# A change to a kernel

A Trainium2 kernel in raw Bass. Each change is traced through the code before it is run; then its result is given, and at the end why.

## The inputs

From the reference program:

~~~python
D_MODEL = 1024
BATCH = 1
SEQ = 256
DEPTH = 2
DEC_BATCH = 8
DEC_SEQ = 4
PAST_LEN = 2048
PAGE_SIZE = 128
N_GDN_HEADS = 4
GDN_HEAD_DIM = 128
GDN_WIDTH = N_GDN_HEADS * GDN_HEAD_DIM
GDN_CONV_WIDTH = 4
GDN_CHUNK = 64
CONF_WIDTH = D_MODEL - GDN_WIDTH
CONF_GROUPS = 4
CONF_KERNEL = 31
D_FF_DENSE = 2816
N_EXPERTS = 8
TOP_K = 2
D_FF_EXPERT = 3584
MOE_BLOCK = 128
N_DENSE_LAYERS = (DEPTH + 1) // 2
N_MOE_LAYERS = DEPTH // 2
N_MOD = 6
RMS_EPS = 1e-6
LN_EPS = 1e-5
QKV_WIDTH = 3 * GDN_WIDTH
IN_WIDTH = QKV_WIDTH + GDN_WIDTH + 2 * N_GDN_HEADS + 2 * CONF_WIDTH
kernel_name = "hybrid_gdn_conformer_adaln_moe_step"
~~~

The reference program's inputs, by name, type and shape:

~~~text
x_prompt: float32 [1, 256, 1024]
x_sample: float32 [8, 4, 1024]
c_prompt: float32 [1, 1024]
c_sample: float32 [8, 1024]
state_gdn: float32 [2, 8, 4, 128, 128]
state_gdn_conv: float32 [2, 8, 3, 1536]
state_conf_conv: float32 [2, 8, 30, 512]
w_ada: float32 [2, 1024, 6144]
b_ada: float32 [2, 6144]
g_norm1: float32 [2, 1024]
g_norm2: float32 [2, 1024]
w_in: float32 [2, 1024, 3080]
w_gdn_conv: float32 [2, 4, 1536]
a_log: float32 [2, 4]
dt_bias: float32 [2, 4]
g_gdn_out: float32 [2, 128]
w_conf_dw: float32 [2, 31, 512]
b_conf_dw: float32 [2, 512]
g_conf_ln: float32 [2, 512]
b_conf_ln: float32 [2, 512]
w_out: float32 [2, 1024, 1024]
w_ff_gate: float32 [1, 1024, 2816]
w_ff_up: float32 [1, 1024, 2816]
w_ff_down: float32 [1, 2816, 1024]
w_router: float32 [1, 1024, 8]
b_router: float32 [1, 8]
w_exp_gate: float32 [1, 8, 1024, 3584]
w_exp_up: float32 [1, 8, 1024, 3584]
w_exp_down: float32 [1, 8, 3584, 1024]
g_final: float32 [1024]
~~~

## The kernel

This version passes the check below. Parts that the changes do not touch are left out, as marked.

~~~python
from contextlib import ExitStack
import numpy as np
import concourse.bass as bass
from concourse import mybir
F32 = mybir.dt.float32
F32R = mybir.dt.float32r
I32 = mybir.dt.int32
ACT = mybir.ActivationFunctionType
ALU = mybir.AluOpType
AX = mybir.AxisListType
P = 128
D = 1024
KD = D // P
DEPTH = 2
TP, NB, TD = 256, 8, 4
TS = NB * TD
T = TP + TS
NC_ = 1 + NB
# ... lines 19 to 23 left out
MODS = 6
FT = 2816 // P
NE = 8
FC = 3584 // 512
# ... lines 28 to 32 left out
UNIT = 2048
# ... lines 34 to 52 stand in the diff
_conf = [[COL_U + c * P, COL_G + c * P] for c in range(CT)]
# ... lines 54 to 63 left out
def expert_units():
    order = []
# ... lines 66 to 71 left out
    at, out = 0, {}
# ... lines 73 to 77 left out
for _l in range(DEPTH):
# ... lines 79 to 82 left out
PCOL, NPAR = columns(_sizes)
LEVELS = [2, 4, 8, 16, 32, 64]
CCOL, NCONST = columns(
# ... lines 86 to 90 left out
def constants():
    c = np.zeros((P, NCONST), np.float32)
    def put(name, a):
        lo, _ = CCOL[name]
        c[:a.shape[0], lo:lo + a.shape[1]] = a
# ... lines 96 to 103 left out
    for s in LEVELS:
        put(f"mt{s}", low(s).T)
    put("before", i < j)
    put("iota", np.broadcast_to(j, (P, P)))
    same = (i // TD == j // TD) & (i < TS) & (j < TS)
# ... lines 109 to 115 stand in the diff
    put("one", np.ones((P, 1)))
    put("ipart", i)
    put("valid", i < TS)
    put("rank", np.broadcast_to(NE - np.tile(np.arange(NE), 3)[None, :], (P, 3 * NE)))
    put("eye8", np.eye(NE))
    return c
class Steps:
    def __init__(self, eng, sem, at=0, extra=None):
        self.eng, self.sem, self.n, self.extra = eng, sem, at, extra
# ... lines 125 to 128 left out
def later(value, it=None, per=0):
    return value if it is None else it * per + value
def program(nc, units, x_in, c_in, par_in, const_in, gdn_in, qst_in, cst_in,
            y_out, gdnp_out, gdns_out, qst_out, cst_out):
    ctx = ExitStack()
    with ctx:
        base = (nc.sbuf_base + 63) // 64 * 64
        room = nc.sbuf_usable_end - base - 64
        ctx.enter_context(nc.sbuf_tensor("arena", [P, room // 4], F32))
        cursor = [base]
        def at(name, offset, cols, dt=F32):
            return nc.alloc_sbuf_tensor_at(name, [P, cols], dt, offset=offset)
        def keep(name, cols, dt=F32):
            offset = cursor[0]
            cursor[0] = (offset + cols * 4 + 31) // 32 * 32
            assert cursor[0] <= base + room, (name, cursor[0] - base - room)
            return at(name, offset, cols, dt)
        raw = [keep(f"raw{i}", UNIT) for i in range(NRAW)]
        whi = [keep(f"whi{i}", UNIT, F32R) for i in range(NSPLIT)]
        wlo = [keep(f"wlo{i}", UNIT, F32R) for i in range(NSPLIT)]
        x = keep("x", KD * T)
        par = keep("par", NPAR)
        con = keep("con", NCONST)
# ... lines 152 to 158 stand in the diff
        posT = keep("posT", T)
        npass_i = keep("npass_i", 1, I32)
        r0 = cursor[0]
        h_hi = at("h_hi", r0, KD * T, F32R)
        h_lo = at("h_lo", r0 + 9216, KD * T, F32R)
# ... lines 164 to 170 stand in the diff
        yc = at("yc", r0 + 55296, CT * T)
# ... lines 172 to 181 left out
        S = at("S", r0 + 32768, H * P)
# ... lines 183 to 206 left out
        ps = ctx.enter_context(nc.psum_tensor("ps", [P, 8, 512], F32))
# ... lines 208 to 218 left out
        def pc(name, lo=0, n=None):
            a, b = PCOL[name]
            return par[:, a + lo:(b if n is None else a + lo + n)]
        def cc(name, rows=P, cols=None):
            a, b = CCOL[name]
            return con[0:rows, a:(b if cols is None else a + cols)]
# ... lines 225 to 232 left out
        mod3 = [m[:, :].rearrange("p (s k c) -> p s k c", s=MODS, k=KD) for m in mod]
        gain3 = [g[:, :].rearrange("p (k c) -> p k c", k=KD) for g in gain]
        sem = lambda name: ctx.enter_context(nc.semaphore(name))
# ... lines 236 to 242 stand in the diff
        tap_prompt, taps_ready, taps_summed = sem("tap_prompt"), sem("taps_ready"), sem("taps_summed")
        dve_step, act_step = sem("dve_step"), sem("act_step")
        cs_ready, cstat_ready, expa_ready = sem("cs_ready"), sem("cstat_ready"), sem("expa_ready")
        row_ready, modT_ready, mod_ready = sem("row_ready"), sem("modT_ready"), sem("mod_ready")
        x_ready, sq_ready, ss_ready, rstd_ready = sem("x_ready"), sem("sq_ready"), sem("ss_ready"), sem("rstd_ready")
        hf_ready, hhi_ready, hlo_ready = sem("hf_ready"), sem("hhi_ready"), sem("hlo_ready")
        pad_ready, ab_done, ab_copied, conv_done = sem("pad_ready"), sem("ab_done"), sem("ab_copied"), sem("conv_done")
        silu_done = sem("silu_done")
        pool_step, pconv_done, psilu_done = sem("pool_step"), sem("pconv_done"), sem("psilu_done")
        qsq_ready, qss_ready, qrs_ready, qn_ready = sem("qsq_ready"), sem("qss_ready"), sem("qrs_ready"), sem("qn_ready")
# ... lines 253 to 277 left out
        psel_ready, gx_done, gx_copied, gt_done, gw_done, hthi_ready, htlo_ready, ptsel_ready = (
            sem(n) for n in ("psel_ready", "gx_done", "gx_copied", "gt_done", "gw_done", "hthi_ready", "htlo_ready", "ptsel_ready"))
        eg_gate, eg_prod, eT_done, eahi_ready, ealo_ready = (
            sem(n) for n in ("eg_gate", "eg_prod", "eT_done", "eahi_ready", "ealo_ready"))
        yhi_ready, ylo_ready, scat_done, facc_added, pass_step = (
            sem(n) for n in ("yhi_ready", "ylo_ready", "scat_done", "facc_added", "pass_step"))
        tiles = {}
        uses, done = [0] * 4, [0]
        def place(key, bank, unit=None):
            if unit is None:
# ... lines 288 to 307 stand in the diff
        def _(sp):
# ... lines 309 to 316 stand in the diff
            for u in range(NRAW):
                load(u, u, first=True)
                if u == 1:
                    sp.dma_start(con[:, :], const_in).then_inc(con_loaded, 16)
# ... lines 321 to 331 stand in the diff
            with sp.Fori(0, n_pass) as p_:
                with sp.Fori(0, NE) as e_:
                    for k in range(PER_EXPERT):
# ... lines 335 to 337 left out
            sp.wait_ge(raw_in[U_MOE % NRAW], landed(U_MOE))
            sp.wait_ge(y_ready, 1)
            sp.dma_start(y_out[:, 0:KD * T // 2], hf[:, 0:KD * T // 2]).then_inc(y_sent, 16)
# ... lines 341 to 347 left out
        def _(pool):
# ... lines 349 to 429 left out
            pool.wait_ge(st_out, 64 * DEPTH)
# ... lines 431 to 438 left out
            pool.wait_ge(p_out, 16 * DEPTH)
# ... lines 440 to 450 stand in the diff
                return ps[0:rows, bank, 0:H * n].rearrange("p (h n) -> p h n", h=H)
            def wait_tile(key, it=None, per=0):
# ... lines 453 to 461 stand in the diff
            def norm(n):
                for d in range(KD):
                    act.wait_ge(x_ready, KD * (n - 1) + d + 1) if n else act.wait_ge(x_loaded, 16)
                    act.activation(kt(sqx[n])[:, d], x3[:, d], ACT.Square).then_inc(sq_ready, 1)
                act.wait_ge(ss_ready, n + 1)
                rsqrt(rstd[:, :], ps[:, 0 if n < 4 and n != 2 else 7, 0:T], 1.0 / D, "eps6", rstd_ready)
            def round_h(n):
                for half in range(2):
                    ks = slice(4 * half, 4 * half + 4)
                    act.wait_ge(hf_ready, 2 * n + half + 1)
                    act.activation(hi3[:, ks], hf3[:, ks], ACT.Copy).then_inc(hhi_ready, 1)
            def silu_tile(l, m):
# ... lines 474 to 479 left out
                act.activation(kt(qkv, QKV_T)[:, m, 0:TP], src[:, 0:TP], ACT.Silu)
                act.activation(seqs(kt(qkv, QKV_T)[:, m]),
                               src[:, QSAMP:QSAMP + NB * QSEG].rearrange("p (b s) -> p b s", s=QSEG)[:, :, 0:TD],
# ... lines 483 to 491 stand in the diff
                        if c:
                            ub, uu, _ = tiles[(("in", l), CONF_UNITS[c - 1], 0)]
                            act.wait_ge(bank_free[ub], uu + 1)
                        act.activation(sg[:, 0:T], ps[:, bank, 0:T], ACT.Sigmoid).then_inc(bank_free[bank], 1)
                    elif i < I_Z:
                        if i == I_QKV:
                            act.wait_ge(pads_in, 32 * (l + 1))
                        for s in range(2):
                            m = 2 * (i - I_QKV) + s
                            bank = wait_tile((("in", l), i, s))
                            act.activation(qp3[:, m, CW - 1:QSAMP], ps[:, bank, 0:TP], ACT.Copy)
                            act.activation(qp3[:, m, QSAMP:QPAD].rearrange("p (b s) -> p b s", s=QSEG)[:, :, CW - 1:QSEG],
                                           seqs(ps[:, bank]), ACT.Copy).then_inc(bank_free[bank], 1)
                    else:
                        for s in range(2):
                            bank = wait_tile((("in", l), i, s))
                            act.activation(kt(zs, H)[:, 2 * (i - I_Z) + s], ps[:, bank, 0:T], ACT.Silu)\
                                .then_inc(bank_free[bank], 1)
                    if i >= 4:
# ... lines 511 to 521 stand in the diff
            def block_start(l, b, blk_i, n):
# ... lines 523 to 566 left out
            def mixer(l):
# ... lines 568 to 630 left out
                act.activation(hi3[:, 4:8], kt(yc, CT), ACT.Copy).then_inc(mhi_ready, 1)
                square_out(l, 2, slice(TP, T))
                act.wait_ge(oss_ready, 2 * l + 2)
                rsqrt(kt(ors, H)[:, :, TP:T], ps[:, 0:8:2, 0:TS], 1.0 / P, "eps6", ors_ready)
# ... lines 635 to 670 stand in the diff
                act.wait_ge(bank_free[ub], later(uu, it, 3))
                act.activation(sg[:, (i % 2) * T:(i % 2) * T + T], ps[:, bank, 0:T], ACT.Silu).then_inc(bank_free[bank], 1)
                act.wait_ge(bank_free[ub], later(uu + 1, it, 3))
                dst = act_hi[:, i * T:(i + 1) * T] if it is None else act_hi[:, bass.ds(it * (6 * T) + i * T, T)]
                act.activation(dst, ctmp[:, (i % 2) * 316:(i % 2) * 316 + T], ACT.Copy).then_inc(ahi_ready, 1)
            act.wait_ge(st_out, 64)
            with act.Fori(0, N_UP // 6) as i:
                for c in range(6):
                    up(c, i)
# ... lines 680 to 692 stand in the diff
            act.activation(ex, lg, ACT.Exp).then_inc(lexp_ready, 1)
            for b in range(3):
                n = TS if b == 2 else P
                if b == 2:
                    act.wait_ge(pad_ready, DEPTH + 1)
                act.wait_ge(tokT_done, b + 1)
                act.activation(tok_hi[0:n, b * D:(b + 1) * D].rearrange("p (a n) -> p a n", a=2),
                               ps[0:n, 2 * b:2 * b + 2, :], ACT.Copy).then_inc(tok_hi_ready, 1)
            act.wait_ge(npass_ready, 1)
            n_pass = act.value_load(npass_i[0:1, 0:1], min_val=1, max_val=3)
            def gather(g, q, part, bank=7):
# ... lines 704 to 706 left out
                elif part < 4:
                    act.wait_ge(gt_done, g * 2 + part - 1)
                    act.activation(ht_hi[q][:, (part - 2) * 512:(part - 1) * 512], ps[:, bank, :], ACT.Copy).then_inc(hthi_ready, 1)
            with act.Fori(0, n_pass) as p_:
                for part in range(4):
                    gather(p_ * (NE + 1), 0, part, part)
                with act.Fori(0, NE // 2) as pair:
                    for q in range(2):
                        it = p_ * NE + pair * 2 + q
                        def round_hidden(c):
# ... lines 717 to 725 stand in the diff
                                if c:
                                    round_hidden(c - 1)
                            if (kind, c, half) == ("d", FC - 2, 1):
                                round_hidden(FC - 1)
# ... lines 730 to 745 stand in the diff
            def bank_heads(bank, rows, n):
                return ps[0:rows, bank, 0:H * n].rearrange("p (h n) -> p h n", h=H)
            def wait_tile(key, it=None, per=0):
# ... lines 749 to 763 stand in the diff
            def norm(n):
                l, shift = n // 2, mod3[n // 2][:, 3 * (n % 2)]
                if n:
                    dve.wait_ge(x_ready, KD * n)
                    dve.wait_ge(rstd_ready, n + 1)
# ... lines 769 to 775 stand in the diff
                    for k in range(4 * half, 4 * half + 4):
                        dve.tensor_scalar(hf3[:, k, 0:TP], sq3[:, k, 0:TP], gain3[n][:, k, 0:1], shift[:, k, 0:1],
                                          ALU.mult, ALU.add)
                    ks = slice(4 * half, 4 * half + 4)
                    sample = lambda t: t[:, ks, TP:T].rearrange("p k (b t) -> p k b t", t=TD)
                    step(dve.tensor_tensor(sample(hf3), sample(sq3), per_token(gain3[n][:, ks]), ALU.mult))
                    dve.tensor_tensor(sample(hf3), sample(hf3), per_token(shift[:, ks]), ALU.add).then_inc(hf_ready, 1)
                for half in range(2):
                    ks = slice(4 * half, 4 * half + 4)
                    dve.wait_ge(hhi_ready, 2 * n + half + 1)
                    dve.tensor_tensor(lo3[:, ks], hf3[:, ks], hi3[:, ks].bitcast(F32), ALU.subtract).then_inc(hlo_ready, 1)
# ... lines 787 to 804 left out
            def conv_tile(l, m):
                bank, use, _ = tiles[(("in", l), I_QKV + m // 2, m % 2)]
# ... lines 807 to 821 left out
                taps[0] += n
# ... lines 823 to 829 stand in the diff
                    v = i - (I_QKV + H + 1)
                    if 0 <= v < H:
                        conv_tile(l, CONV_POOL + v)
                    if i == 1:
                        copy_rates(l)
                    fill(l, taps_in(l, i))
                    if i in CONF_UNITS:
                        c = CONF_UNITS.index(i)
                        bank = wait_tile((("in", l), i, 0))
                        gb, gu, _ = tiles[(("in", l), i, 1)]
                        dve.wait_ge(bank_free[gb], gu + 1)
# ... lines 841 to 849 stand in the diff
# ... lines 850 to 1021 left out
            def add_gated(src, gate, d, read):
                tmp = stmp[d % 2].rearrange("p (b t) -> p b t", t=TD)
                step(dve.tensor_tensor(tmp, seqs(src), gate[:, d, 1:NC_].unsqueeze(2).to_broadcast([P, NB, TD]), ALU.mult))
                last = dve.scalar_tensor_tensor(x3[:, d, 0:TP], src[:, 0:TP], gate[:, d, 0:1], x3[:, d, 0:TP],
                                                ALU.mult, ALU.add)
# ... lines 1027 to 1053 stand in the diff
                    if i + 1 < H:
                        spread(l, i + 1)
# ... lines 1056 to 1062 stand in the diff
                dve.wait_ge(s, later(v, it, 6))
# ... lines 1064 to 1066 left out
                dve.wait_ge(ahi_ready, later(i + 1, it, 6))
                cols = slice(i * T, (i + 1) * T) if it is None else bass.ds(it * (6 * T) + i * T, T)
                dve.tensor_tensor(act_lo[:, cols], tmp, act_hi[:, cols].bitcast(F32), ALU.subtract).then_inc(alo_ready, 1)
            dve.wait_ge(st_out, 64)
            with dve.Fori(0, N_UP // 6) as i:
                for c in range(6):
                    up(c, i)
            for c in range(N_UP // 6 * 6, N_UP):
# ... lines 1075 to 1086 stand in the diff
            step(dve.memset(lg, 0.0))
# ... lines 1088 to 1095 left out
            dve.tensor_tensor(g3(lg), g3(lg), wide(m1), ALU.subtract).then_inc(lsub_ready, 1)
# ... lines 1097 to 1161 left out
            with dve.Fori(0, n_pass) as p_:
# ... lines 1163 to 1165 left out
                with dve.Fori(0, NE // 2) as pair:
                    for q in range(2):
                        it = p_ * NE + pair * 2 + q
                        g = p_ * (NE + 1) + pair * 2 + (q + 1)
                        def rest_hidden(c):
                            dve.wait_ge(eahi_ready, it * FC + c + 1)
# ... lines 1172 to 1183 stand in the diff
                                rest_hidden(FC - 1)
# ... lines 1185 to 1198 left out
            end = dve.snap(n_pass * (NE * KD))
# ... lines 1200 to 1207 left out
            dve.tensor_tensor(hf3, sq3, pc("gf").unsqueeze(2).to_broadcast([P, KD, T]), ALU.mult).then_inc(y_ready, 1)
        @block.tensor
        def _(pe):
            mm = pe.matmul
# ... lines 1212 to 1215 left out
            def three(out, w_hi, w_lo, x_hi, x_lo, start, stop):
# ... lines 1217 to 1237 stand in the diff
                    last = mm(ps[:, banks[i], 0:src3.shape[2]], cc("ones"), src3[:, i], start=True, stop=True)
                last.then_inc(done, 1)
            def norm(n):
                bank = 0 if n < 4 and n != 2 else 7
                if n % 2:
                    bank, use, _ = tiles[(("out", n // 2), 2, 0)]
                    pe.wait_ge(bank_free[bank], use + 1)
                for k in range(KD):
                    pe.wait_ge(sq_ready, KD * n + k + 1)
                    last = mm(ps[:, bank, 0:T], cc("ones"), kt(sqx[n])[:, k], start=(k == 0), stop=(k == KD - 1))
                last.then_inc(ss_ready, 1)
            def pair(phase, i, u, ready=None, it=None):
                pe.wait_ge(lo_split, later(u + 1, it, 6))
                for s in range(2):
                    bank, use, _ = tiles[(phase, i, s)]
                    if use:
                        pe.wait_ge(bank_free[bank], later(use, it, 3))
                    for k in range(KD):
                        if ready is not None and i == 0 and s == 0 and k % 4 == 0:
                            pe.wait_ge(ready[0], ready[1] + k // 4)
                        w = slice((s * KD + k) * P, (s * KD + k + 1) * P)
                        last = three(ps[:, bank, 0:T], whi[u % NSPLIT][:, w], wlo[u % NSPLIT][:, w], hi3[:, k], lo3[:, k],
                                     k == 0, k == KD - 1)
                    last.then_inc(unit_used if s else tile_done, 1)
# ... lines 1262 to 1317 left out
            def states_kq(l, h):
# ... lines 1319 to 1321 left out
                for b in range(NB):
                    cols = slice((h * NB + b) * 2 * TD, (h * NB + b + 1) * 2 * TD)
                    last = mm(ps[:, 4, cols], sst[h][:, b * P:(b + 1) * P], wq[:, cols], start=True, stop=True)
                if h == H - 1:
                    last.then_inc(swq_done, 1)
# ... lines 1327 to 1333 stand in the diff
                sums(kt(hf)[:, 4:8], 4, range(4, 8), qss_ready)
# ... lines 1335 to 1413 left out
                sums(kt(osq, H)[:, :, TP:T], H, range(0, 8, 2), oss_ready)
# ... lines 1415 to 1421 stand in the diff
                        bank, use, _ = tiles[(("out", l), i, s)]
                        if first:
# ... lines 1424 to 1431 left out
                        if not first:
                            last.then_inc(unit_used if s else tile_done, 1)
# ... lines 1434 to 1436 left out
                    for half in range(2):
# ... lines 1438 to 1451 stand in the diff
                for b in range(3):
                    n = TS if b == 2 else P
                    for k in range(KD):
# ... lines 1455 to 1484 stand in the diff
                if f == 0:
                    pe.wait_ge(bank_free[bank], use)
                w = slice((n % 16) * P, (n % 16 + 1) * P)
                cols = slice(f * T, (f + 1) * T)
                last = three(ps[:, bank, 0:T], whi[u % NSPLIT][:, w], wlo[u % NSPLIT][:, w], act_hi[:, cols], act_lo[:, cols],
                             f == 0, f == FT - 1)
                if n % 16 == 15:
                    last.then_inc(unit_used, 1)
# ... lines 1493 to 1502 stand in the diff
            pe.wait_ge(hf_ready, 8)
            pe.wait_ge(rstd_ready, 4)
            a, _ = PCOL["wr"]
# ... lines 1506 to 1561 left out
            with pe.Fori(0, n_pass) as p_:
                for part in range(5):
                    gather(p_ * (NE + 1), 0, part, part if part < 4 else 7)
                with pe.Fori(0, NE // 2) as pair:
                    for q in range(2):
# ... lines 1567 to 1574 left out
                        for k, (kind, c, half) in enumerate(expert_units()):
                            if (kind, half) == ("u", 0) and c:
# ... lines 1577 to 1583 stand in the diff
                                    pe.wait_ge(ealo_ready, it * FC + c + 1)
                                bank, a_hi, a_lo, first, end = 5 + half, at_hi, at_lo, c == 0, c == FC - 1
                                off = 0
                            else:
                                if c >= 2 and half == 0:
                                    pe.wait_ge(eg_gate if kind == "g" else eg_prod, it * FC + c - 1)
                                bank, first, end = (0 if kind == "g" else 2) + c % 2, half == 0, half == 1
# ... lines 1591 to 1632 left out
    pair = np.stack([w_gate[0].reshape(D, FT, P), w_up[0].reshape(D, FT, P)], 2).reshape(D, 2 * FT * P)
# ... lines 1634 to 1636 left out
    for k, (kind, c, half) in enumerate(expert_units()):
# ... lines 1638 to 1658 left out
    def put(name, a):
        lo, hi = PCOL[name]
        par[:, lo:hi] = a.reshape(P, hi - lo)
# ... lines 1662 to 1713 left out
~~~

## The check

Each version is built for the chip and then run in the instruction-level simulator with its race detector on. The run must end, and the outputs must be finite and agree with the reference within bounds. A version can fail by a data race, a semaphore race, a deadlock, NaN or inf, wrong values, a read of memory that it has not written, or a refusal by the build. The simulator fills memory that was never written with NaN and refuses most reads of bytes that still belong to an earlier tile. The race detector takes semaphore waits and drains, with what follows from them, as order. Queue order serves between TensorE's matmuls and transposes, except in the row-tile case below; on another engine it does not order a compute instruction's write after an earlier compute instruction's read, whatever the distance. It also counts as data races, when nothing orders them, two engines on one PSUM bank and 32-partition quadrant, reads included; two matmuls from different row tiles of one tiling mode into one bank and quadrant; and two Pool instructions in which different Q7 cores both read or both write the same 16 partitions, the cores being counted from each operand's start partition. A wait on an engine's compute instruction covers its earlier compute instructions. Most reads of SBUF or PSUM bytes last written under another tensor's name are refused, padding included.

## Change 1, to the kernel above

~~~diff
--- before.py
+++ after.py
@@ -34,19 +34,37 @@
 NRAW, NSPLIT, LEAD = 6, 3, 2
 N_ADA, N_IN, N_OUT, N_UP, N_DOWN = 24, 12, 4, FT, FT * KD // 16
 PER_EXPERT = FC * 6
-U_IN, U_OUT = [0, 0], [0, 0]
-U_IN[0] = N_ADA
-U_OUT[0] = U_IN[0] + N_IN + N_ADA
-U_UP = U_OUT[0] + N_OUT
-U_DOWN = U_UP + N_UP
-U_IN[1] = U_DOWN + N_DOWN
-U_OUT[1] = U_IN[1] + N_IN
-U_MOE = U_OUT[1] + N_OUT
+M_ADA = N_ADA // 2
+M_FIRST = 2 * KD // 4
+ADA_HEAD = [(0, m) for m in range(M_FIRST)]
+_rest = [(0, m) for m in range(M_FIRST, M_ADA)] + [(1, m) for m in range(M_FIRST)]
+ADA_BEHIND = [dict(zip(range(N_IN), _rest)),
+              dict(zip((0, 1, 3, 4, 6, 7, 9, 10), [(1, m) for m in range(M_FIRST, M_ADA)]))]
+SEQUENCE = [("ada", l, 2 * m + half) for l, m in ADA_HEAD for half in range(2)]
+for _l in range(DEPTH):
+    for _i in range(N_IN):
+        SEQUENCE.append(("in", _l, _i))
+        if _i in ADA_BEHIND[_l]:
+            SEQUENCE += [("ada", ADA_BEHIND[_l][_i][0], 2 * ADA_BEHIND[_l][_i][1] + half) for half in range(2)]
+    SEQUENCE += [("out", _l, _i) for _i in range(N_OUT)]
+    if _l == 0:
+        SEQUENCE += [("up", 0, _i) for _i in range(N_UP)] + [("down", 0, _i) for _i in range(N_DOWN)]
+PLACE = {key: u for u, key in enumerate(SEQUENCE)}
+U_OUT = [PLACE["out", l, 0] for l in range(DEPTH)]
+U_UP, U_DOWN, U_MOE = PLACE["up", 0, 0], PLACE["down", 0, 0], len(SEQUENCE)
 N_UNITS = U_MOE + NE * PER_EXPERT
+SPLIT_UNITS = [u for u, key in enumerate(SEQUENCE) if key[0] != "ada"]
+SPLIT_AT = {u: s for s, u in enumerate(SPLIT_UNITS)}
+ADA_AT = {u: n for n, u in enumerate(u for u, key in enumerate(SEQUENCE) if key[0] == "ada")}
+S_OUT, S_IN = [SPLIT_AT[u] for u in U_OUT], [SPLIT_AT[PLACE["in", l, 0]] for l in range(DEPTH)]
+S_UP, S_DOWN, S_MOE = SPLIT_AT[U_UP], SPLIT_AT[U_DOWN], len(SPLIT_UNITS)
+MOE_SHIFT = U_MOE - S_MOE
+def unit_of(s):
+    return SPLIT_UNITS[s] if s < S_MOE else s + MOE_SHIFT
 def in_unit(l, i):
-    return U_IN[l] + (3 * i if l == 0 else i)
+    return PLACE["in", l, i]
 def ada_unit_of(l, v):
-    return v if l == 0 else U_IN[0] + 3 * (v // 2) + 1 + v % 2
+    return PLACE["ada", l, v]
 COL_Z, COL_B, COL_U, COL_G = 1536, 2048, 2056, 2568
 I_QKV, I_Z = 2, 2 + QKV_T // 2
 CONF_UNITS = (0, 1, 10, 11)
@@ -109,7 +127,7 @@
     put("triS", same & (i <= j))
     put("afterS", same & (i > j))
     put("seqp", np.arange(TS)[:, None] // TD == np.arange(NB)[None, :])
-    put("comb", np.concatenate([np.eye(NC_), np.eye(NC_)]))
+    put("comb", np.concatenate([np.eye(P // 4, NC_)] * 4) * (i % (P // 4) < NC_))
     put("eps6", np.full((P, 1), 1e-6))
     put("eps5", np.full((P, 1), 1e-5))
     put("epsq", np.full((P, 1), P * 1e-6))
@@ -152,7 +170,7 @@
         mod = [keep(f"mod{l}", MODS * KD * NC_) for l in range(DEPTH)]
         gain = [keep(f"gain{i}", KD * NC_) for i in range(2 * DEPTH)]
         rstd = keep("rstd", T)
-        cstat = keep("cstat", KD * 2 * NC_, F32R)
+        cstat = keep("cstat", KD * P // 4)
         sg = keep("sg", 2 * T)
         ctmp = keep("ctmp", 2 * COLUMNS_IN)
         small = keep("small", 576)
@@ -164,7 +182,7 @@
         hf = at("hf", r0 + 18432, KD * T)
         sq = at("sq", r0 + 27648, KD * T)
         cs = at("cs", r0, KD * NC_)
-        modrow = [[at(f"modrow{l}_{i}", r0 + o + 2048 * i, 512) for i in range(3)] for l, o in enumerate((18432, 27648))]
+        modrow = [[at(f"modrow{t}_{i}", r0 + o + 2048 * i, 512) for i in range(3)] for t, o in enumerate((18432, 27648))]
         sqx = [at(f"sqx{n}", r0 + o, KD * T) for n, o in enumerate((9216, 18432, 0, 18432, 18432))]
         qkv = at("qkv", r0 + 36864, QKV_T * T)
         zs = at("zs", r0 + 50688, H * T)
@@ -236,7 +254,7 @@
         raw_in = [sem(f"raw_in{i}") for i in range(NRAW)]
         hi_split = sem("hi_split")
         lo_split = sem("lo_split")
-        unit_used = sem("unit_used")
+        unit_used, ada_used = sem("unit_used"), sem("ada_used")
         tile_done = sem("tile_done")
         bank_free = [sem(f"bank_free{i}") for i in range(4)]
         con_loaded, par_loaded, x_loaded, c_loaded = sem("con_loaded"), sem("par_loaded"), sem("x_loaded"), sem("c_loaded")
@@ -288,20 +306,23 @@
                 done[0] += 1
             tiles[key] = (bank, uses[bank], (tile_done, done[0]) if unit is None else (unit_used, unit + 1))
             uses[bank] += 1
-        def place_pairs(phase, unit_of, n):
+        def place_pairs(phase, first, n):
             for i in range(n):
                 place((phase, i, 0), 2 * (i % 2))
-                place((phase, i, 1), 2 * (i % 2) + 1, unit_of(i))
+                place((phase, i, 1), 2 * (i % 2) + 1, first + i)
         def place_down():
             for d in range(KD):
                 end = FT * (d + 1)
-                place(("down", d), d % 4, U_DOWN + end // 16 - 1 if end % 16 == 0 else None)
-        place_pairs(("in", 0), lambda i: in_unit(0, i), N_IN)
-        place_pairs(("out", 0), lambda i: U_OUT[0] + i, N_OUT)
-        place_pairs("up", lambda i: U_UP + i, N_UP)
+                place(("down", d), d % 4, S_DOWN + end // 16 - 1 if end % 16 == 0 else None)
+        place_pairs(("in", 0), S_IN[0], N_IN)
+        place_pairs(("out", 0), S_OUT[0], N_OUT)
+        place_pairs("up", S_UP, N_UP)
         place_down()
-        place_pairs(("in", 1), lambda i: in_unit(1, i), N_IN)
-        place_pairs(("out", 1), lambda i: U_OUT[1] + i, N_OUT)
+        place_pairs(("in", 1), S_IN[1], N_IN)
+        place_pairs(("out", 1), S_OUT[1], N_OUT)
+        order = [(l, m) for _, l, m in sorted((u, l, v // 2) for (kind, l, v), u in PLACE.items() if kind == "ada" and v % 2)]
+        PAIRS_DONE = {(l, second): 1 + max(n for n, (l_, m) in enumerate(order) if l_ == l and (m >= M_FIRST) == bool(second))
+                      for l in range(DEPTH) for second in range(2)}
         uses_at = {l: [tiles[(("in", l), N_IN - 2 + b // 2, b % 2)][1] + 1 for b in range(4)] for l in range(DEPTH)}
         block = ctx.enter_context(nc.Block())
         @block.sync
@@ -309,8 +330,11 @@
             sp.dma_start(cs[:, :], c_in).then_inc(c_loaded, 16)
             def load(u, index, it=None, per=0, first=False):
                 at_ = sp.snap(index * (P * UNIT)) if it is not None else index * (P * UNIT)
-                if not first:
-                    sp.wait_ge(lo_split, later(u - NRAW + 1, it, per))
+                before = u - NRAW
+                if not first and before in ADA_AT:
+                    sp.wait_ge(ada_used, ADA_AT[before] + 1)
+                elif not first:
+                    sp.wait_ge(lo_split, later(SPLIT_AT[before] + 1 if before < U_MOE else before - MOE_SHIFT + 1, it, per))
                 src = flat[bass.ds(at_, P * UNIT)].rearrange("(p n) -> p n", p=P)
                 sp.dma_start(raw[u % NRAW][:, :], src).then_inc(raw_in[u % NRAW], 16)
             flat = units.rearrange("u p n -> (u p n)")
@@ -321,11 +345,7 @@
                     sp.dma_start(x[:, :], x_in).then_inc(x_loaded, 16)
                 if u == 3:
                     sp.dma_start(par[:, :], par_in).then_inc(par_loaded, 16)
-            turns = U_MOE // NRAW - 1
-            with sp.Fori(0, turns) as i:
-                for u in range(NRAW, 2 * NRAW):
-                    load(u, i * NRAW + u, i, NRAW)
-            for u in range((turns + 1) * NRAW, U_MOE + NRAW):
+            for u in range(NRAW, U_MOE + NRAW):
                 load(u, u)
             sp.wait_ge(npass_ready, 1)
             n_pass = sp.value_load(npass_i[0:1, 0:1], min_val=1, max_val=3)
@@ -440,11 +460,12 @@
         @block.scalar
         def _(act):
             step = Steps(act, act_step)
-            def split_hi(u, it=None, per=0):
+            def split_hi(s, it=None, per=0):
+                u = unit_of(s)
                 act.wait_ge(raw_in[u % NRAW], later(16 * (u // NRAW + 1), it, per // NRAW * 16))
-                if u >= NSPLIT:
-                    act.wait_ge(unit_used, later(u - NSPLIT + 1, it, per))
-                act.activation(whi[u % NSPLIT][:, :], raw[u % NRAW][:, :], ACT.Copy).then_inc(hi_split, 1)
+                if s >= NSPLIT:
+                    act.wait_ge(unit_used, later(s - NSPLIT + 1, it, per))
+                act.activation(whi[s % NSPLIT][:, :], raw[u % NRAW][:, :], ACT.Copy).then_inc(hi_split, 1)
             def heads(t, rows, n):
                 return t[0:rows, 0:H * n].rearrange("p (h n) -> p h n", h=H)
             def bank_heads(bank, rows, n):
@@ -453,9 +474,10 @@
                 bank, use, (s, v) = tiles[key]
                 act.wait_ge(s, later(v, it, per))
                 return bank
-            def row_copy(l, j, bank, used, it=None):
-                act.wait_ge(unit_used, later(used, it, 6))
-                act.activation(modrow[l][j % 3][0:2 * NC_, :], ps[0:2 * NC_, bank, :], ACT.Copy).then_inc(row_ready, 1)
+            def row_copy(l, m, place, bank):
+                n = ADA_AT[ada_unit_of(l, 2 * m + 1)]
+                act.wait_ge(ada_used, n + 1)
+                act.activation(modrow[place][n // 2 % 3][:, :], ps[:, bank, :], ACT.Copy).then_inc(row_ready, 1)
             def rsqrt(out, in_, scale, eps, done):
                 step(act.activation(out, in_, ACT.Ln, bias=cc(eps), scale=scale))
                 act.activation(out, out, ACT.Exp, scale=-0.5).then_inc(done, 1)
@@ -483,9 +505,9 @@
                                ACT.Silu).then_inc(done, 1)
             def project_in(l):
                 for i in range(N_IN):
-                    split_hi(in_unit(l, i) + LEAD)
-                    if l == 0 and i:
-                        row_copy(1, i - 1, 5 + (i - 1) % 2, ada_unit_of(1, 2 * i - 1) + 1)
+                    split_hi(S_IN[l] + i + LEAD)
+                    if i - 1 in ADA_BEHIND[l]:
+                        row_copy(*ADA_BEHIND[l][i - 1], 1, 5 + (i - 1) % 2)
                     if i in CONF_UNITS:
                         c = CONF_UNITS.index(i)
                         bank = wait_tile((("in", l), i, 1))
@@ -511,11 +533,8 @@
                         silu_tile(l, i - 4)
                     if i >= 8:
                         silu_tile(l, CONV_POOL + i - 8)
-                    if l == 0:
-                        split_hi(in_unit(l, i) + 1 + LEAD)
-                        split_hi(in_unit(l, i) + 2 + LEAD)
-                if l == 0:
-                    row_copy(1, N_IN - 1, 5 + (N_IN - 1) % 2, ada_unit_of(1, 2 * N_IN - 1) + 1)
+                if N_IN - 1 in ADA_BEHIND[l]:
+                    row_copy(*ADA_BEHIND[l][N_IN - 1], 1, 5 + (N_IN - 1) % 2)
             def gate_rows(l, b, blk_i, n):
                 src = gg[0:n, blk_i * H:(blk_i + 1) * H].unsqueeze(2).to_broadcast([n, H, P])
                 act.activation(heads(blk[b]["MT"], n, P), src, ACT.Copy).then_inc(gb_ready, 1)
@@ -635,36 +654,28 @@
                 act.wait_ge(o_ready, l + 1)
                 act.activation(hi3[:, 0:4], kt(oall, H), ACT.Copy).then_inc(mhi_ready, 1)
             act.wait_ge(c_loaded, 16)
-            act.activation(cs[:, :], cs[:, :], ACT.Silu).then_inc(cs_ready, 1)
             act.wait_ge(cs_ready, 1)
-            cst3 = cstat[:, :].rearrange("p (k c) -> p k c", k=KD)
-            act.activation(cst3[:, :, 0:NC_], cs[:, :].rearrange("p (k c) -> p k c", k=KD), ACT.Copy).then_inc(cstat_ready, 1)
-            for u in range(LEAD):
-                split_hi(u)
+            act.activation(cstat[:, :].rearrange("p (k c) -> p k c", k=KD)[:, :, 0:NC_],
+                           cs[:, :].rearrange("p (k c) -> p k c", k=KD), ACT.Silu).then_inc(cstat_ready, 1)
             act.wait_ge(con_loaded, 16)
             norm(0)
             act.wait_ge(par_loaded, 16)
             for l in range(DEPTH):
                 a, _ = PCOL[f"alog{l}"]
                 act.activation(par[:, a:a + 12], par[:, a:a + 12], ACT.Exp).then_inc(expa_ready, 1)
-            def ada(c, it=None):
-                split_hi(c + LEAD, it, 6)
-                if c % 2:
-                    row_copy(0, c // 2, 4 + c // 2 % 3, c + 1, it)
-            for c in range(6):
-                ada(c)
-            with act.Fori(0, N_ADA // 6 - 1) as i:
-                for c in range(6, 12):
-                    ada(c, i)
+            for n, (l, m) in enumerate(ADA_HEAD):
+                row_copy(l, m, 0, 4 + n % 3)
+            for s in range(LEAD):
+                split_hi(s)
             round_h(0)
             project_in(0)
             mixer(0)
             for i in range(N_OUT):
-                split_hi(U_OUT[0] + i + LEAD)
+                split_hi(S_OUT[0] + i + LEAD)
             norm(1)
             round_h(1)
             def up(i, it=None):
-                split_hi(U_UP + i + LEAD, it, 6)
+                split_hi(S_UP + i + LEAD, it, 6)
                 bank, use, (s, v) = tiles[("up", i, 0)]
                 act.wait_ge(s, later(v, it, 6))
                 ub, uu, _ = tiles[("up", i, 1)]
@@ -680,13 +691,13 @@
             for c in range(N_UP // 6 * 6, N_UP):
                 up(c)
             for i in range(N_DOWN):
-                split_hi(U_DOWN + i + LEAD)
+                split_hi(S_DOWN + i + LEAD)
             norm(2)
             round_h(2)
             project_in(1)
             mixer(1)
             for i in range(N_OUT):
-                split_hi(U_OUT[1] + i + LEAD)
+                split_hi(S_OUT[1] + i + LEAD)
             norm(3)
             round_h(3)
             act.wait_ge(lsub_ready, 1)
@@ -717,9 +728,9 @@
                             act.wait_ge(eT_done, it * FC + c + 1)
                             act.activation(at_hi[:, :], ps[:, 4, :], ACT.Copy).then_inc(eahi_ready, 1)
                         for k, (kind, c, half) in enumerate(expert_units()):
-                            split_hi(U_MOE + k + LEAD, it, PER_EXPERT)
+                            split_hi(S_MOE + k + LEAD, it, PER_EXPERT)
                             if kind == "g" and half:
-                                act.wait_ge(unit_used, later(U_MOE + k + 1, it, PER_EXPERT))
+                                act.wait_ge(unit_used, later(S_MOE + k + 1, it, PER_EXPERT))
                                 if c >= 2:
                                     act.wait_ge(eg_prod, it * FC + c - 1)
                                 act.activation(sge[c % 2][:, :], ps[:, c % 2, :], ACT.Silu).then_inc(eg_gate, 1)
@@ -730,16 +741,16 @@
                             if k - 1 in GATHER_AT:
                                 gather(p_ * (NE + 1) + pair * 2 + (q + 1), 1 - q, GATHER_AT.index(k - 1))
                         act.wait_ge(scat_done, it * KD + KD)
-                        act.wait_ge(unit_used, later(U_MOE + PER_EXPERT, it, PER_EXPERT))
+                        act.wait_ge(unit_used, later(S_MOE + PER_EXPERT, it, PER_EXPERT))
                         act.activation(ye_hi[:, :].rearrange("p (a n) -> p a n", a=2), ps[:, 5:7, :], ACT.Copy,
                                        scale=pslot[q]).then_inc(yhi_ready, 1)
             norm(4)
         @block.vector
         def _(dve):
             step = Steps(dve, dve_step)
-            def split_lo(u, it=None, per=0):
-                dve.wait_ge(hi_split, later(u + 1, it, per))
-                dve.tensor_tensor(wlo[u % NSPLIT][:, :], raw[u % NRAW][:, :], whi[u % NSPLIT][:, :].bitcast(F32),
+            def split_lo(s, it=None, per=0):
+                dve.wait_ge(hi_split, later(s + 1, it, per))
+                dve.tensor_tensor(wlo[s % NSPLIT][:, :], raw[unit_of(s) % NRAW][:, :], whi[s % NSPLIT][:, :].bitcast(F32),
                                   ALU.subtract).then_inc(lo_split, 1)
             def heads(t, rows, n):
                 return t[0:rows, 0:H * n].rearrange("p (h n) -> p h n", h=H)
@@ -749,15 +760,15 @@
                 bank, use, (s, v) = tiles[key]
                 dve.wait_ge(s, later(v, it, per))
                 return bank
-            def modulation(l):
-                dve.wait_ge(modT_ready, 12 * (l + 1))
-                bias = pc(f"b_ada{l}").unsqueeze(2).to_broadcast([P, MODS * KD, NC_])
-                step(dve.tensor_tensor(mod[l][:, :].rearrange("p (k c) -> p k c", c=NC_),
-                                       ps[:, 7, 0:MODS * KD * NC_].rearrange("p (k c) -> p k c", c=NC_), bias, ALU.add))
-                for i, (s, g) in enumerate(((1, "g1"), (4, "g2"))):
-                    g9 = pc(f"{g}{l}").unsqueeze(2).to_broadcast([P, KD, NC_])
-                    last = dve.scalar_tensor_tensor(gain3[2 * l + i], mod3[l][:, s], 1.0, g9, ALU.add, ALU.mult)
-                last.then_inc(mod_ready, 1)
+            def modulation(l, second):
+                dve.wait_ge(modT_ready, PAIRS_DONE[l, second])
+                ks = slice(2 * KD, MODS * KD) if second else slice(0, 2 * KD)
+                bias = pc(f"b_ada{l}")[:, ks].unsqueeze(2).to_broadcast([P, ks.stop - ks.start, NC_])
+                step(dve.tensor_tensor(mod[l][:, :].rearrange("p (k c) -> p k c", c=NC_)[:, ks],
+                                       ps[:, 7, 0:MODS * KD * NC_].rearrange("p (k c) -> p k c", c=NC_)[:, ks], bias, ALU.add))
+                g9 = pc(f"g{1 + second}{l}").unsqueeze(2).to_broadcast([P, KD, NC_])
+                dve.scalar_tensor_tensor(gain3[2 * l + second], mod3[l][:, 1 + 3 * second], 1.0, g9, ALU.add, ALU.mult)\
+                    .then_inc(mod_ready, 1)
             def rate(n, half):
                 ks = slice(4 * half, 4 * half + 4)
                 step(dve.tensor_tensor(sq3[:, ks], x3[:, ks], rstd[:, :].unsqueeze(1).to_broadcast([P, 4, T]), ALU.mult))
@@ -769,7 +780,7 @@
                 if n % 2:
                     dve.wait_ge(p_out, 8 * (n + 1))
                     dve.wait_ge(sst_done, H * (n + 1) // 2)
-                dve.wait_ge(mod_ready, l + 1)
+                dve.wait_ge(mod_ready, n + 1)
                 for half in range(2):
                     if n:
                         rate(n, half)
@@ -823,7 +834,7 @@
             def project_in(l):
                 taps[0] = 0
                 for i in range(N_IN):
-                    split_lo(in_unit(l, i) + LEAD)
+                    split_lo(S_IN[l] + i + LEAD)
                     if i == 0:
                         dve.wait_ge(pads_in, 32 * (l + 1))
                         dve.wait_ge(pad_ready, l + 1)
@@ -841,9 +852,6 @@
                         dve.tensor_tensor(cp3[:, c, CK - 1:CSAMP], ps[:, bank, 0:TP], sg[:, 0:TP], ALU.mult)
                         dst = cp3[:, c, CSAMP:CPAD].rearrange("p (b s) -> p b s", s=CSEG)[:, :, CK - 1:CSEG]
                         dve.tensor_tensor(dst, seqs(ps[:, bank]), seqs(sg), ALU.mult).then_inc(bank_free[bank], 1)
-                    if l == 0:
-                        split_lo(in_unit(l, i) + 1 + LEAD)
-                        split_lo(in_unit(l, i) + 2 + LEAD)
             def copy_rates(l):
                 step(dve.memset(ab, 0.0))
                 dve.wait_ge(ab_done, l + 1)
@@ -1027,27 +1035,22 @@
                 if read is not None:
                     last.then_inc(read, 1)
                 dve.tensor_tensor(seqs(x3[:, d]), seqs(x3[:, d]), tmp, ALU.add).then_inc(x_ready, 1)
-            cst3 = cstat[:, :].rearrange("p (k c) -> p k c", k=KD)
-            dve.wait_ge(cstat_ready, 1)
-            dve.tensor_tensor(cst3[:, :, NC_:2 * NC_], cs[:, :].rearrange("p (k c) -> p k c", k=KD),
-                              cst3[:, :, 0:NC_].bitcast(F32), ALU.subtract).then_inc(cstat_ready, 1)
-            for u in range(LEAD):
-                split_lo(u)
+            dve.memset(cstat[:, :], 0.0).then_inc(cs_ready, 1)
             dve.wait_ge(rstd_ready, 1)
             for half in range(2):
                 rate(0, half)
-            with dve.Fori(0, N_ADA // 6) as i:
-                for c in range(6):
-                    split_lo(c + LEAD, i, 6)
             dve.wait_ge(par_loaded, 16)
-            modulation(0)
+            modulation(0, 0)
+            for s in range(LEAD):
+                split_lo(s)
             norm(0)
             project_in(0)
-            modulation(1)
+            modulation(0, 1)
+            modulation(1, 0)
             mixer(0)
             def project_out(l):
                 for i in range(N_OUT):
-                    split_lo(U_OUT[l] + i + LEAD)
+                    split_lo(S_OUT[l] + i + LEAD)
                     for s in range(2):
                         residual((("out", l), i, s), l, 2, 2 * i + s)
                     new_states(l, i)
@@ -1056,7 +1059,7 @@
             project_out(0)
             norm(1)
             def up(i, it=None):
-                split_lo(U_UP + i + LEAD, it, 6)
+                split_lo(S_UP + i + LEAD, it, 6)
                 gb, gu, _ = tiles[("up", i, 0)]
                 bank, use, (s, v) = tiles[("up", i, 1)]
                 dve.wait_ge(bank_free[gb], later(gu + 1, it, 3))
@@ -1075,12 +1078,13 @@
                 up(c)
             d = 0
             for i in range(N_DOWN):
-                split_lo(U_DOWN + i + LEAD)
+                split_lo(S_DOWN + i + LEAD)
                 while d < KD and (FT * (d + 1) - 1) // 16 == i:
                     residual(("down", d), 0, 5, d)
                     d += 1
             norm(2)
             project_in(1)
+            modulation(1, 1)
             mixer(1)
             project_out(1)
             norm(3)
@@ -1172,12 +1176,12 @@
                             dve.tensor_tensor(at_lo[:, :], ps[:, 4, :], at_hi[:, :].bitcast(F32), ALU.subtract)\
                                 .then_inc(ealo_ready, 1)
                         for k, (kind, c, half) in enumerate(expert_units()):
-                            split_lo(U_MOE + k + LEAD, it, PER_EXPERT)
+                            split_lo(S_MOE + k + LEAD, it, PER_EXPERT)
                             if kind == "g" and half and c:
                                 rest_hidden(c - 1)
                             if kind == "u" and half:
                                 dve.wait_ge(eg_gate, it * FC + c + 1)
-                                dve.wait_ge(unit_used, later(U_MOE + k + 1, it, PER_EXPERT))
+                                dve.wait_ge(unit_used, later(S_MOE + k + 1, it, PER_EXPERT))
                                 dve.tensor_tensor(ae[c % 2][:, :], ps[:, 2 + c % 2, :], sge[c % 2][:, :], ALU.mult)\
                                     .then_inc(eg_prod, 1)
                             if (kind, c, half) == ("d", FC - 2, 1):
@@ -1217,21 +1221,21 @@
                 mm(out, w_hi, x_hi, start=start, stop=False)
                 mm(out, w_hi, x_lo, start=False, stop=False)
                 return mm(out, w_lo, x_hi, start=False, stop=stop)
-            def ada_unit(u, half, bank, it=None):
-                pe.wait_ge(lo_split, later(u + 1, it, 6))
+            def ada_pair(l, m, bank):
                 cst3 = cstat[:, :].rearrange("p (k c) -> p k c", k=KD)
-                for k in range(4):
-                    for i, w in enumerate((whi, wlo)):
-                        last = mm(ps[0:2 * NC_, bank, :], cst3[:, 4 * half + k], w[u % NSPLIT][:, k * 512:(k + 1) * 512],
-                                  start=(half == 0 and k == 0 and i == 0), stop=(half == 1 and k == 3 and i == 1))
-                last.then_inc(unit_used, 1)
-            def ada_columns(l, j, rows_at, it=None):
-                pe.wait_ge(row_ready, later(rows_at, it, 3))
+                for half in range(2):
+                    u = ada_unit_of(l, 2 * m + half)
+                    pe.wait_ge(raw_in[u % NRAW], 16 * (u // NRAW + 1))
+                    for k in range(4):
+                        last = mm(ps[32 * k:32 * k + 32, bank, :], cst3[:, 4 * half + k], raw[u % NRAW][:, k * 512:(k + 1) * 512],
+                                  start=(half == 0), stop=(half == 1))
+                    last.then_inc(ada_used, 1)
+            def ada_columns(l, m, place):
+                n = ADA_AT[ada_unit_of(l, 2 * m + 1)] // 2
+                pe.wait_ge(row_ready, n + 1)
                 for q in range(4):
-                    c = (4 * j + q) * NC_
-                    cols = slice(c, c + NC_) if it is None else bass.ds(it * (12 * NC_) + c, NC_)
-                    last = mm(ps[:, 7, cols], modrow[l][j % 3][0:2 * NC_, q * P:(q + 1) * P], cc("comb", 2 * NC_),
-                              start=True, stop=True)
+                    c = (4 * m + q) * NC_
+                    last = mm(ps[:, 7, c:c + NC_], modrow[place][n % 3][:, q * P:(q + 1) * P], cc("comb"), start=True, stop=True)
                 last.then_inc(modT_ready, 1)
             def sums(src3, n, banks, done):
                 for i in range(n):
@@ -1327,7 +1331,7 @@
             def mixer(l):
                 pe.wait_ge(qsq_ready, l + 1)
                 pe.wait_ge(ab_copied, l + 1)
-                pe.wait_ge(mod_ready, DEPTH)
+                pe.wait_ge(mod_ready, 3 + l)
                 for b in range(4):
                     pe.wait_ge(bank_free[b], uses_at[l][b])
                 sums(kt(hf)[:, 0:4], 4, range(4), qss_ready)
@@ -1415,7 +1419,7 @@
                 pe.wait_ge(ors_ready, 2 * l + 2)
             def project_out(l):
                 for i in range(N_OUT):
-                    u = U_OUT[l] + i
+                    u = S_OUT[l] + i
                     pe.wait_ge(lo_split, u + 1)
                     parts = [(0, 4), (1, 4), (0, 0), (1, 0)] if i == 0 else [(0, 4), (0, 0), (1, 4), (1, 0)]
                     for s, first in parts:
@@ -1438,14 +1442,15 @@
                         last = mm(ps[:, 4 + 2 * (i % 2) + half, :], heads(blk[1]["MT"], TS, P)[:, i],
                                   vx[0:TS, half * 512:(half + 1) * 512], start=True, stop=True)
                     last.then_inc(sst_done, 1)
-            pe.wait_ge(cstat_ready, 2)
+            pe.wait_ge(cstat_ready, 1)
+            ada_pair(*ADA_HEAD[0], 4)
             pe.wait_ge(con_loaded, 16)
-            norm(0)
-            with pe.Fori(0, N_ADA // 6) as i:
-                for c in range(6):
-                    ada_unit(c, c % 2, 4 + c // 2 % 3, i)
-                    if c % 2:
-                        ada_columns(0, c // 2, c // 2 + 1, i)
+            for n in range(1, len(ADA_HEAD)):
+                ada_pair(*ADA_HEAD[n], 4 + n % 3)
+                if n == 1:
+                    norm(0)
+                ada_columns(*ADA_HEAD[n - 1], 0)
+            ada_columns(*ADA_HEAD[-1], 0)
             def token_rates(l):
                 pe.wait_ge(hf_ready, 4 * l + 2)
                 a, _ = PCOL[f"wab{l}"]
@@ -1455,30 +1460,33 @@
                         last = mm(ps[0:n, 4, 8 * b:8 * b + 8], hf3[:, k, b * P:b * P + n], par[:, a + 8 * k:a + 8 * k + 8],
                                   start=(k == 0), stop=(k == KD - 1))
                 last.then_inc(ab_done, 1)
-            for i in range(N_IN):
-                pair(("in", 0), i, in_unit(0, i), (hlo_ready, 1))
-                if i == 0:
-                    token_rates(0)
-                    pe.wait_ge(mod_ready, 1)
-                    pe.wait_ge(rstd_ready, 1)
-                else:
-                    ada_columns(1, i - 1, N_IN + i)
-                for half in range(2):
-                    ada_unit(ada_unit_of(1, 2 * i + half), half, 5 + i % 2)
-            ada_columns(1, N_IN - 1, 2 * N_IN)
+            def project_in(l):
+                for i in range(N_IN):
+                    pair(("in", l), i, S_IN[l] + i, (hlo_ready, 4 * l + 1))
+                    if i == 0:
+                        token_rates(l)
+                        pe.wait_ge(mod_ready, 1 + 2 * l)
+                        pe.wait_ge(rstd_ready, 1 + 2 * l)
+                    elif i - 1 in ADA_BEHIND[l]:
+                        ada_columns(*ADA_BEHIND[l][i - 1], 1)
+                    if i in ADA_BEHIND[l]:
+                        ada_pair(*ADA_BEHIND[l][i], 5 + i % 2)
+                if N_IN - 1 in ADA_BEHIND[l]:
+                    ada_columns(*ADA_BEHIND[l][N_IN - 1], 1)
+            project_in(0)
             mixer(0)
             project_out(0)
             norm(1)
             with pe.Fori(0, N_UP // 6) as i:
                 pe.wait_ge(hlo_ready, 4)
                 for c in range(6):
-                    pair("up", c, U_UP + c, None, i)
+                    pair("up", c, S_UP + c, None, i)
             for c in range(N_UP // 6 * 6, N_UP):
-                pair("up", c, U_UP + c)
+                pair("up", c, S_UP + c)
             pe.wait_ge(alo_ready, N_UP)
             for n in range(FT * KD):
                 d, f = divmod(n, FT)
-                u = U_DOWN + n // 16
+                u = S_DOWN + n // 16
                 bank, use, _ = tiles[("down", d)]
                 if n % 16 == 0:
                     pe.wait_ge(lo_split, u + 1)
@@ -1493,10 +1501,7 @@
                 elif f == FT - 1:
                     last.then_inc(tile_done, 1)
             norm(2)
-            for i in range(N_IN):
-                pair(("in", 1), i, in_unit(1, i), (hlo_ready, 5))
-                if i == 0:
-                    token_rates(1)
+            project_in(1)
             mixer(1)
             project_out(1)
             norm(3)
@@ -1577,7 +1582,7 @@
                                 hidden_rows(c - 1)
                             if (kind, c, half) == ("d", FC - 1, 0):
                                 hidden_rows(FC - 1)
-                            u = U_MOE + k
+                            u = S_MOE + k
                             pe.wait_ge(lo_split, later(u + 1, it, PER_EXPERT))
                             if kind == "d":
                                 if half == 0:
~~~

### Trace

1. Hunks in order.
- Constants: `SEQUENCE`, `PLACE`, split index `s` apart from unit index `u`. `ADA_HEAD` = (0,0..3); `ADA_BEHIND[0]` = (0,4..11),(1,0..3) at i=0..11; `ADA_BEHIND[1]` = (1,4..11) at i=0,1,3,4,6,7,9,10.
- `comb`: four stacked 32×9 identities, 128 rows.
- `cstat`: 256 columns of F32. `modrow`: renamed index. New semaphore `ada_used`.
- `place_pairs` uses S indices; `PAIRS_DONE` is new.
- SP `load`: waits on `ada_used` or `lo_split`; loop unrolled.
- ACT: `split_hi`, `row_copy` (128 partitions), Silu into `cstat`, head reordered.
- DVE: `split_lo`, `modulation(l, second)`, `cstat` memset, `mod_ready` n+1.
- PE: `ada_pair` reads `raw`, writes four quadrants; `ada_columns`; common `project_in`; `mixer` waits `3 + l`.

2. Numbers. Head units are u=0..7. ("in",0,i) is u=8+3i, with its ada pair at 9+3i and 10+3i. U_OUT[0]=44, U_UP=48, U_DOWN=70, ("in",1,0)=81, U_OUT[1]=109, U_MOE=113. The old total 24+12+24+4+22+11+12+4 is also 113. S_IN=[0,49], S_OUT=[12,61], S_UP=16, S_DOWN=38, S_MOE=65, MOE_SHIFT=48. Since U_MOE is still 113, expert slots `u % NRAW` are unchanged. In `up`, u=s+32 and s+LEAD reaches 39, still inside the contiguous up/down run, so the step of 6 per trip holds. SP's load inside the expert loop is left out (lines 335 to 337); the call goes through `load`, where before=113+k gives `before - 48 + 1` = s+1.

3. `comb` shape: the (128,9) array times `i % 32 < 9`. `i` is a column vector, as `put("ipart", i)` requires, so the product is (128,9). The column sizes are left out; the width of 9 is unchanged.

4. `cstat`. DVE memsets all 256 columns and increments `cs_ready`; ACT waits `cs_ready >= 1` and `c_loaded`, writes columns 0:9 of each 32, and increments `cstat_ready`; PE waits 1. Every byte is written under that name. `cs` lies at r0 under `h_hi`: ACT reads it, and the next printed write there is `round_h(0)`, after `hf_ready`, which follows `rstd_ready` from a later ACT instruction. That wait covers the Silu.

5. `ada_pair` matmuls. The stationary operand is [128,32] fp32, the moving operand [128,512] fp32, the output partitions 32k:32k+32. Start partitions 0/32/64/96 are the positions the Trainium skill's page "TensorE: Matmul & The Clock Gate" allows, all in row tile 0; it also notes a hardware bug for a quadrant 3 in its bus table, so k=3 carries some refusal risk. Does `start=(half == 0)` of k=1 clear the group of k=0? The Trainium skill's page "PSUM — Partial Sum Buffer" says the clear covers the bank only on the quadrants written, so the four groups are independent. `comb` sums the four quadrants, rows 9..31 being zero.

6. Raw slot reuse. Load 6 waits `ada_used >= 1`, raised by the last matmul of half 0 of pair (0,0). Load 8 waits `ada_used >= 3`. Load 14 (before=8, s=0) waits `lo_split >= 1`, which follows `hi_split`. Load 15 (before=9, ADA_AT=8) waits 9. Each slot has one load in flight.

7. Head on PE: pair0 in bank 4, pair1 bank 5, `norm(0)` bank 0, columns0, pair2 bank 6, columns1, pair3 bank 4, columns2, columns3. Is bank 4 rewritten under ACT's copy of pair0? Columns0 waited `row_ready >= 1` earlier on PE. `modrow[0][0]` is rewritten by copy n=3 after `ada_used >= 8`, raised by a matmul behind columns0. ACT runs `norm(0)` first and needs `ss_ready`, which PE gives after pair1 with no ACT need beyond the Silu into `cstat` and the squares. No cycle here. `modrow[0]` aliases `hf`; DVE writes `hf` after `modulation(0,0)`, which waits `modT_ready >= 4`.

8. Lookahead deadlock in layer 0? `split_hi(0)` and `(1)` need u=8 and 11; load 11 waits `ada_used >= 6`, given in the head. At i=0, `split_hi(2)` needs u=14, whose load waits `lo_split >= 1`; DVE does that before `norm(0)`. At step i, `split_hi(i+2)` needs u=14+3i, with before=8+3i, which is s=i, long split. Intervening loads 12+3i and 13+3i wait on ada pair i-1, which PE runs after pair i-1 and columns i-2; ACT made copy i-2 in step i-1. At i=10, s=12 is u=44, before=38 (s=10); at i=11, u=45, before=39, ada pair 10, which needs copy 9, made in step 10. In `project_out(0)`, u=46 to 49 wait on pair 10, s=11 and pair 11, all done. The chain advances.

9. Layer 1: in0=81, ada 82,83, in1=84, ada 85,86, in2=87, in3=88, 89,90, in4=91, 92,93, in5=94. `split_hi` of in0 and in1 happens at the end of the down loop; loads 81..84 wait on down units 75..78. At i=1, u=88 waits before=82, ada pair 0, which PE runs after `mod_ready >= 3`, `rstd_ready >= 3`, both met. At i=2, u=91 waits 85 (pair behind i=1), which follows columns for i=0, copied in ACT step 1. At i=3, u=94 waits in3's `lo_split`, split in step 1; loads 92, 93 wait 86 and in2. No cycle appears.

10. Counts. `order` gives PAIRS_DONE (0,0)=4, (0,1)=12, (1,0)=16, (1,1)=24. `mod_ready` runs 1, then 2 and 3 after `project_in(0)`, then 4. `norm(n)` waits n+1; `mixer` waits 3 and 4. Row index n//2 runs 4..15 and 16..23, matching `row_ready >= n+1`.

11. Bank 7. DVE reads it in `modulation(0,0)`; PE's next columns follow `mod_ready >= 1`. Does `modulation(0,1)` read bank 7 while PE still writes columns for (1,0..3)? It waits only `modT_ready >= 12`, but it follows DVE's `project_in(0)`. At i=11, a CONF unit, DVE waits `bank_free[gb] >= gu+1`, from ACT's sigmoid after tile (11,1). Pair 11 follows columns for i=9 only; PE then issues columns for i=10 (`elif i - 1 in ADA_BEHIND`), pair ada 11, and columns for i=11.

12. Follow it. Columns i=10 is pair (1,2), count 15; i=11 is (1,3), count 16. Both write `ps[:, 7, ...]` on all partitions. DVE's last printed waits in `project_in(0)`: `hi_split` for s=13, which ACT raises at the start of step 11 after `unit_used >= 11` (pair 10); tile (11,0); `bank_free` for (11,1), implying completion of pair 11. None reaches a PE instruction after pair 11. ACT's copy in step 11, ahead of its sigmoid, waits on `ada_used` of pair 10, also earlier. The left-out `fill` and `conv_tile` concern taps and in-tiles issued before. Conversely, PE's columns 15 and 16 wait only `row_ready` 15 and 16 from ACT, which depend on nothing DVE does after `project_in`. The old code waited `modT_ready >= 24`, all columns; the new first call waits 12.

13. Worse, the columns overlap. Pair (0,m) writes columns 36m..36m+36; (1,0..3) writes 0..144, and `modulation(0,1)` reads k=16..47, columns 144..432. The bytes are disjoint, so values would survive, but the check counts two engines on one bank and quadrant. DVE's read of bank 7 and PE's writes 15 and 16 have no order in either direction.

14. Remaining places. `modulation(1,0)` waits 16 and `(1,1)` waits 24, both final counts. In layer 1, bank 7 holds `norm(2)` sums until `rstd_ready >= 3`, which PE waits on. `modrow[1]` aliases `sq`, written after ada pairs that follow `hlo_ready`. Banks 5 and 6 at layer 1: pair i=3 reuses bank 6 after columns i=1 waited on its copy; i=6 reuses bank 5 after columns i=4.

15. Weighing. A build refusal of the quadrant-3 fp32 matmul would come first but is only possible. The unordered bank-7 pair of steps 11 to 13 rests on printed lines and holds on every schedule. The forecast is a data race at `modulation(0, 1)`.

Verdict before the run: it fails with a data race (chance of passing: 10 in 100).

### Result

The version failed with a data race.

~~~text
PsumBankConflict: PSUM bank conflict (core 0): DVE READ(ps) and the earlier PE WRITE(ps) both use PSUM bank 7, partitions 0-31, and nothing orders them: the earlier instruction is PE instruction #788 and engine DVE is only synchronized with PE instructions through #784.
Prior Instruction I-6273 :  PE Matmult out=[dt.float32@ps_set+3683:[[4096, 128], [1, 9]]] in=[dt.float32@con_63_set+2056:[[2104, 128], [1, 9]], dt.float32@modrow1_2_87_set+384:[[512, 128], [1, 128]]] start_tensor_calc=True stop_tensor_calc=True tile_size=(128, 128) tile_position=(0, 0)  update:S[modT_ready]++1
Current Instruction I-3193 : DVE TensorTensor wait:S[modT_ready]>=12 out=[dt.float32@mod0_64_set+144:[[432, 128], [1, 288]]] in=[dt.float32@ps_set+3728:[[4096, 128], [1, 288]], dt.float32@par_62_set+16:[[770, 128], [1, 32], [0, 9]]] op=AluOpType.add  update:S[dve_step]++1
~~~

## Why change 1 failed

Another version passed the same check. Against the failing version:

~~~diff
--- before.py
+++ after.py
@@ -320,9 +320,8 @@
         place_down()
         place_pairs(("in", 1), S_IN[1], N_IN)
         place_pairs(("out", 1), S_OUT[1], N_OUT)
-        order = [(l, m) for _, l, m in sorted((u, l, v // 2) for (kind, l, v), u in PLACE.items() if kind == "ada" and v % 2)]
-        PAIRS_DONE = {(l, second): 1 + max(n for n, (l_, m) in enumerate(order) if l_ == l and (m >= M_FIRST) == bool(second))
-                      for l in range(DEPTH) for second in range(2)}
+        first = len(ADA_HEAD) + len(ADA_BEHIND[0])
+        PAIRS_DONE = {(0, 0): len(ADA_HEAD), (0, 1): first, (1, 0): first, (1, 1): 2 * M_ADA}
         uses_at = {l: [tiles[(("in", l), N_IN - 2 + b // 2, b % 2)][1] + 1 for b in range(4)] for l in range(DEPTH)}
         block = ctx.enter_context(nc.Block())
         @block.sync
~~~

The message names the `ada_columns` matmul writing `ps_set+3683`. Bank 7 starts at 7·512 = 3584, so this is column 99 = (4·2+3)·9: m=2, q=3. With `modrow1_2` (n=14, 14%3=2) that is pair (1,2), the 15th `modT_ready` increment. The DVE read at `ps_set+3728` is column 144, 288 wide: `modulation(0, 1)`, waiting `modT_ready>=12`.

The cause is `PAIRS_DONE[0, 1]`, computed from `order` as the last pair whose columns the call needs, (0,11), count 12. PE goes on writing pairs (1,0..3) into bank 7 as counts 13 to 16. DVE's waits inside `project_in(0)` reach `pair` i=11 (likely #784), which covers 13 and 14. Columns 15 and 16 are issued after it and wait only on `row_ready`, so nothing orders them against the read.

The deciding rule is the check's: two engines on one bank and quadrant need an order. The Trainium skill's page "PSUM — Partial Sum Buffer" agrees, for disjoint columns too: where such accesses overlap in time, a chip raises a collision error and readers mostly get wrong data (not run on a chip).

The repair sets `(0, 1): first`, with first = 4+12 = 16, so the read follows all four; `pe.wait_ge(mod_ready, 3 + l)` holds `mixer`'s bank-7 writes back. This is a cure. The earlier kernel's `modulation(1)` waited 24, its final count.

The trace in hindsight. Steps 11 and 12 decided it; the message names their count 15, pair (1,2). Step 13 is false twice. "The columns overlap": writes 15 and 16 cover columns 72 to 144 and the read 144 to 432, which are disjoint, as the step then says itself. "Values would survive": by the PSUM page a read colliding in the same bank and quadrant mostly returns wrong data even at disjoint columns. Step 5's doubt is settled for the build, which accepted the quadrant-3 matmul; chip behaviour is not run. Step 2 (the expert-loop load), step 3 (shape of `i`, column sizes) and step 12 (`fill`, `conv_tile`) rested on left-out lines.

To carry over. When a read of a PSUM bank is split into parts with smaller wait counts, check each count against the last TensorE write into that bank and quadrant that can still be in flight, not only against the writes whose columns the part reads.
